# A change to a kernel

A Trainium2 kernel in raw Bass. Each change is traced through the code before it is run; then its result is given, and at the end why.

## The inputs

From the reference program:

~~~python
D_MODEL = 1024
BATCH = 1
SEQ = 256
DEPTH = 2
D_A = 512
CONV_WIDTH = 3
H_B = 4
DK_B = 128
DV_B = 128
D_BK = H_B * DK_B
D_BV = H_B * DV_B
HGRN_CHUNK = 16
G_C = 4
GC_CH = 128
D_C = G_C * GC_CH
SGU_CHUNK = 128
D_FF = 2816
N_EXPERTS = 8
TOP_K = 2
D_FF_EXPERT = 2816
N_DENSE = (DEPTH + 1) // 2
N_MOE = DEPTH // 2
N_IN = 3 * D_A + 2 * D_BK + 2 * D_BV + 2 * D_C + 3 * D_MODEL
EPS = 1e-6
LB_FLOOR = 1e-30
kernel_name = "hybrid_conv_hgrn2_gmlp_moe_adaln"
_drawn_inputs = setup_inputs
def setup_inputs(seed: int = 0) -> dict:
    key = jax.random.key(seed)
    ks = jax.random.split(key, 32)
    f32 = jnp.float32
    def nrm(k, shape, scale):
        return jax.random.normal(k, shape, f32) * scale
    return {
        "x": nrm(ks[0], (BATCH, SEQ, D_MODEL), 1.0),
        "c": nrm(ks[1], (BATCH, D_MODEL), 1.0),
        "ada_w": nrm(ks[2], (DEPTH, D_MODEL, 6 * D_MODEL), D_MODEL ** -0.5),
        "ada_b": nrm(ks[3], (DEPTH, 6 * D_MODEL), 0.02),
        "norm_mix_w": 1.0 + nrm(ks[4], (DEPTH, D_MODEL), 0.02),
        "norm_ffn_w": 1.0 + nrm(ks[5], (DEPTH, D_MODEL), 0.02),
        "w_in": nrm(ks[6], (DEPTH, D_MODEL, N_IN), D_MODEL ** -0.5),
        "conv_w": nrm(ks[7], (DEPTH, CONV_WIDTH, D_A), CONV_WIDTH ** -0.5),
        "hgrn_lb_logits": nrm(ks[8], (DEPTH, D_BK), 0.5),
        "hgrn_norm_w": 1.0 + nrm(ks[9], (DEPTH, D_BV), 0.02),
        "sgu_norm_w": 1.0 + nrm(ks[10], (DEPTH, D_C), 0.02),
        "sgu_w": nrm(ks[11], (DEPTH, G_C, SGU_CHUNK, SGU_CHUNK), SGU_CHUNK ** -0.5),
        "sgu_b": 1.0 + nrm(ks[12], (DEPTH, G_C, SGU_CHUNK), 0.1),
        "w_br_a": nrm(ks[13], (DEPTH, D_A, D_MODEL), D_A ** -0.5),
        "w_br_b": nrm(ks[14], (DEPTH, D_BV, D_MODEL), D_BV ** -0.5),
        "w_br_c": nrm(ks[15], (DEPTH, D_C, D_MODEL), D_C ** -0.5),
        "w_o": nrm(ks[16], (DEPTH, D_MODEL, D_MODEL), D_MODEL ** -0.5),
        "ffn_w1": nrm(ks[17], (N_DENSE, D_MODEL, D_FF), D_MODEL ** -0.5),
        "ffn_w3": nrm(ks[18], (N_DENSE, D_MODEL, D_FF), D_MODEL ** -0.5),
        "ffn_w2": nrm(ks[19], (N_DENSE, D_FF, D_MODEL), D_FF ** -0.5),
        "moe_router_w": nrm(ks[20], (N_MOE, D_MODEL, N_EXPERTS), D_MODEL ** -0.5),
        "moe_router_b": nrm(ks[21], (N_MOE, N_EXPERTS), 0.01),
        "moe_w1": nrm(ks[22], (N_MOE, N_EXPERTS, D_MODEL, D_FF_EXPERT), D_MODEL ** -0.5),
        "moe_w3": nrm(ks[23], (N_MOE, N_EXPERTS, D_MODEL, D_FF_EXPERT), D_MODEL ** -0.5),
        "moe_w2": nrm(ks[24], (N_MOE, N_EXPERTS, D_FF_EXPERT, D_MODEL), D_FF_EXPERT ** -0.5),
        "final_norm_w": 1.0 + nrm(ks[25], (D_MODEL,), 0.02),
    }
def setup_inputs(seed=0):
    import zlib
    import numpy as np
    out = dict(_drawn_inputs(seed))
    spreads = {}
    factors = {'hgrn_lb_logits': 3.821,
     'hgrn_norm_w': 14.009,
     'sgu_norm_w': 17.71,
     'moe_router_b': 33.455,
     'final_norm_w': 7.944,
     'norm_ffn_w': 3.29}
    for name, (base, spread) in spreads.items():
        noise = np.random.default_rng([zlib.crc32(name.encode()), seed]).standard_normal(out[name].shape)
        drawn = base * np.exp(spread * noise) if base else spread * noise
        out[name] = __import__('jax').numpy.asarray(drawn.astype(out[name].dtype))
    for name, factor in factors.items():
        out[name] = (out[name] * factor).astype(out[name].dtype)
    return out
~~~

## The kernel

This version passes the check below. Parts that the changes do not touch are left out, as marked.

~~~python
from contextlib import ExitStack
import concourse.bass as bass
from concourse import mybir
P = 128
F32 = mybir.dt.float32
F32R = mybir.dt.float32r
I32 = mybir.dt.int32
U32 = mybir.dt.uint32
U8 = mybir.dt.uint8
ALU = mybir.AluOpType
ACT = mybir.ActivationFunctionType
AX_X = mybir.AxisListType.X
T = 256
TT = T // P
D = 1024
KD = D // P
HB = 4
# ... lines 18 to 20 left out
DEPTH = 2
# ... lines 22 to 24 left out
CAP = 104
# ... lines 26 to 31 left out
HEAD_GROUPS = ["f", "q", "ab", "ac", "ah", "i", "v", "u", "g"]
BRANCHES = ["a", "c", "b"]
ADA_B, C_ROW, LB_ROW, NA_ROWS = 0, 96, 104, 112
NMIX, NFFN, CONV, HNW, SNW, NB_ROWS = 0, 16, 32, 56, 64, 72
PIECE = 1024
# ... lines 37 to 40 left out
RAW = 11
SPL = 6
AHEAD = SPL - 1
assert NPC % RAW == 0 and NPC % SPL == 0 and NPC % 3 == 0
NADA = 6 * DEPTH
ADA_ORDER = [0, 1, 2, 3, 4, 5, 6, 7, 11, 8, 9, 10]
FFN_ADA = [5, 6, 7, 11]
FFN_TAKE = [4, 4] + [3] * 8 + [0]
# ... lines 49 to 90 left out
EVENTS = event_plan()
UNIT_AT = {k: n for n, (k, _) in enumerate(UNITS)}
EVENT_AT = {k: n for n, (k, _) in enumerate(EVENTS)}
def unit_signals():
    used = direct = 0
    signal = {}
    for key, _ in UNITS:
        kind = key[1] if len(key) == 3 and isinstance(key, tuple) else key[0]
# ... lines 99 to 106 stand in the diff
            signal[key] = ("direct", direct, used)
    return signal, used
SIGNAL, NSPLIT = unit_signals()
USED0 = NSPLIT + 1
def dense_pieces():
    sections = iter(ADA_ORDER)
    out = []
    def section():
# ... lines 115 to 121 stand in the diff
                out += [("split", "w_in", l, q * 256, COLS[g], 512) for q in range(4)]
            else:
                out += [("split", "w_in", l, q * 512, COLS[g] + 256 * j, 256) for j in range(2) for q in range(2)]
        for b in BRANCHES:
            gates = [("split", "w_in", l, q * 512, GATE0[b] + 256 * j, 256) for j in range(4) for q in range(2)]
            if b == BRANCHES[0]:
                out += gates + section()
# ... lines 129 to 136 stand in the diff
                out += [("split", w, 0, q * 512, 256 * pair, 256) for w in ("ffn_w1", "ffn_w3") for q in range(2)]
                out += ada[:FFN_TAKE[pair]]
                ada = ada[FFN_TAKE[pair]:]
            assert not ada
            out += [(("down", f), "ffn_w2", 0, f * P, 0, PIECE) for f in range(NF)]
    assert next(sections, None) is None
    return out
# ... lines 144 to 156 stand in the diff
    out = []
    for n in range(NSPLIT):
        who = "G" if heads_piece(n) or n % 2 else "V"
# ... lines 160 to 164 left out
    return sum(1 for _, w in plan[:upto + 1] if w == who)
def program(nc, x, c, ada_w, ada_b, norm_mix_w, norm_ffn_w, w_in, conv_w, lb_logits, hgrn_norm_w,
# ... lines 167 to 169 left out
    with ExitStack() as ctx:
        def sb(name, shape, dt=F32):
            return ctx.enter_context(nc.sbuf_tensor(name, shape, dt))
        def sem(name):
            return ctx.enter_context(nc.semaphore(name))
        psU = [ctx.enter_context(nc.psum_tensor(f"psU{i}", [P, 512], F32)) for i in range(4)]
        psA = [ctx.enter_context(nc.psum_tensor(f"psA{i}", [P, 512], F32)) for i in range(4)]
        T_BANKS = [psA[2 * (EVENT_AT["gather0"] % 2) + j] for j in range(2)]
# ... lines 178 to 183 stand in the diff
        hidE = sb("hidE", [P, 2, NF, CAP], F32R)
        xE = sb("xE", [P, 2, KD, CAP], F32R)
        sb("spare", [P, max(3 * KD * T - 2 * (NF + KD) * CAP, 0) + 2])
        adacc = sb("adacc", [P, D])
        xT = sb("xT", [P, KD, T])
        sig = sb("sig", [P, 4, 512])
        work = sb("work", [P, 10, 1024])
# ... lines 191 to 195 left out
        mod = sb("mod", [P, DEPTH, 48])
        wm = sb("wm", [P, DEPTH, 2, KD])
        cact = sb("cact", [P, KD])
        lbs = sb("lbs", [P, DEPTH, 3, HB])
        ident = sb("ident", [P, P])
        ones = sb("ones", [P, P])
# ... lines 202 to 218 left out
        FB, KB, QB, GB, QT, KT, ITOK, AB, AC, AH = (work[:, j, :] for j in range(10))
        VTOK, UB, GS, YB, OSQ, OSD = AB, AC, KB, FB, KT, QT
# ... lines 221 to 223 left out
        stackB = merged[:, 1, 0:P]
        wrow = AC.rearrange("p (l g s) -> p l g s", l=DEPTH, g=HB)
        htok = work[:, 0:2, :]
        xtok = work[:, 2:4, :]
        oacc = work[:, 4:6, :]
        ye = work[:, 6, :]
# ... lines 230 to 235 stand in the diff
        s_small = sem("small_loaded")
        s_x = sem("x_loaded")
        s_more = sem("later_small_loaded")
# ... lines 239 to 241 left out
        s_afree = sem("ada_products")
        s_mpc = sem("mod_piece_used")
# ... lines 244 to 246 left out
        s_unit = sem("unit_ready")
        s_uA = sem("act_unit_emptied")
        s_uD = sem("dve_unit_emptied")
        s_ev = sem("event_ready")
# ... lines 251 to 257 left out
        s_xr = sem("normed_chunk_ready")
        s_hh = sem("h_high_ready")
# ... lines 260 to 262 left out
        s_sig = sem("sigmoid_ready")
        s_qk = sem("level_operands_ready")
        s_sc = sem("scores_zeroed")
# ... lines 266 to 271 stand in the diff
        s_items = sem("items_ready")
        s_prob = sem("top2_prob_ready")
        s_zero = sem("expert_buffers_zeroed")
# ... lines 275 to 277 left out
        s_raw = [sem(f"piece{i}_loaded") for i in range(RAW)]
        s_hi = sem("act_high_parts")
        s_lo = {"V": sem("dve_low_parts"), "G": sem("pool_low_parts")}
        s_used = sem("pieces_used")
# ... lines 282 to 294 left out
        stacks = [
# ... lines 296 to 304 left out
        more_small = [
# ... lines 306 to 312 left out
        def _(sp):
            xr = x[0].rearrange("(t p) d -> p t d", p=P)
            sp.dma_start(xrow, xr).then_inc(s_x, 16)
            tensors = {"ada_w": ada_w, "w_in": w_in, "w_o": w_o, "ffn_w1": ffn_w1, "ffn_w3": ffn_w3, "ffn_w2": ffn_w2,
                       "w_br_a": w_br_a, "w_br_b": w_br_b, "w_br_c": w_br_c}
            ordinal = {pos: n for n, pos in enumerate(SPLIT_POS)}
            ada_n = {pos: n for n, pos in enumerate(ADA_POS)}
            def released(pos):
                use = PIECES[pos][0]
# ... lines 322 to 338 stand in the diff
                k = PIECE // cols
                src = tensors[name][l, row:row + k * P, col:col + cols].rearrange("(k p) n -> p k n", p=P)
                sp.dma_start(raw[:, pos % RAW, :].rearrange("p (k n) -> p k n", k=k), src) \
                    .then_inc(s_raw[pos % RAW], 16)
            def item_sources(e):
                w1, w3 = (w[0, bass.ds(e, 1)].rearrange("a d f -> (a d) f") for w in (moe_w1, moe_w3))
                w2 = moe_w2[0, bass.ds(e, 1)].rearrange("a f d -> (a f) d")
                src = []
                for g, tiles in enumerate(GROUPS):
                    k = PIECE // (P * len(tiles))
                    cols = slice(tiles[0] * P, (tiles[-1] + 1) * P)
# ... lines 350 to 352 left out
            def load_piece(n, k, src):
                slot = (RAW0 + n) % RAW
                sp.dma_start(raw[:, slot, :].rearrange("p (k n) -> p k n", k=k), src).then_inc(s_raw[slot], 16)
            def first_pieces(i, e):
                for n, (k, src) in enumerate(item_sources(e)[:RAW]):
                    sp.lower_ap(src)
                    who, count = low_part(NPC - RAW + n)
                    sp.wait_ge(s_lo[who], (i - 1) * LOWS[who] + (LOW0[who] + count))
                    load_piece(n, k, src)
            def other_pieces(i, e):
                for n, (k, src) in list(enumerate(item_sources(e)))[RAW:]:
                    sp.lower_ap(src)
                    who, count = low_part(n - RAW)
                    sp.wait_ge(s_lo[who], i * LOWS[who] + (LOW0[who] + count))
# ... lines 367 to 385 left out
        def _(pool):
# ... lines 387 to 428 left out
            with pool.Fori(0, n_items) as i:
                for n in range(NPC):
                    if low_part(n)[0] == "G":
                        pool.wait_ge(s_hi, i * NPC + (NSPLIT + n + 1))
                        slot = (NSPLIT + n) % SPL
                        pool.tensor_tensor(split[:, slot, 1, :], raw[:, (RAW0 + n) % RAW, :],
                                           split[:, slot, 0, :].bitcast(F32), ALU.subtract).then_inc(s_lo["G"], 1)
        @block.tensor
        def _(pe):
            units, events, pieces, direct = [0], [0], [0], [0]
# ... lines 439 to 454 left out
            def mm(o, a, b, start, stop):
                return pe.matmul(o, a, b, start=start, stop=stop, skip_group_check=True)
            def next_split():
                n = pieces[0]
                pieces[0] += 1
                who, count = LOW[n]
                pe.wait_ge(s_lo[who], count)
                return split[:, n % SPL, 0, :], split[:, n % SPL, 1, :]
            def next_direct():
                pos = DIRECT_POS[direct[0]]
                direct[0] += 1
# ... lines 466 to 474 stand in the diff
                for j in range(2):
                    bank = open_unit(key(j))
                    for q in range(2):
                        w = next_split()
                        for m in range(2):
                            for kk in range(4):
# ... lines 481 to 484 left out
                        last.then_inc(s_used, 1)
                    yield j
            def project_rows(key):
                banks = [open_unit(key(tt)) for tt in range(TT)]
                for q in range(4):
# ... lines 490 to 496 left out
                    last.then_inc(s_used, 1)
                    if q % 2:
                        yield q // 2
            def norm_stat(key, count):
                bank, _ = open_event(key)
# ... lines 502 to 506 left out
                last.then_inc(s_ev, 1)
            def ada_sum(s):
                pe.wait_ge(s_afree, ADA_DONE[s])
                bank, _ = open_event(("ada", s))
                for k in range(KD):
                    last = mm(bank[:, k:k + 1], adacc[:, k * P:(k + 1) * P], ones[:, 0:1], True, True)
                last.then_inc(s_ev, 1)
# ... lines 514 to 525 stand in the diff
                else:
                    pe.wait_ge(s_qk, l * (NLEV - 1) + j)
                banks = open_event((l, "lev", j))
                ks, qs = (KB, QB) if j == 0 else (KT, QT)
                for tt in range(TT if j < NLEV - 1 else 1):
                    for h in range(HB):
# ... lines 532 to 534 left out
                last.then_inc(s_ev, 1)
            def sgu_mix(l):
                pe.wait_ge(s_uD, emptied(UNITS, UNIT_AT[(l, "v", 1)], "D"))
                banks = open_event((l, "sgu"))
                for g in range(HB):
                    for tt in range(TT):
                        col = (g % 2) * T + tt * P
                        last = mm(banks[g // 2][:, col:col + P], VTOK[:, tt * 512 + g * P:tt * 512 + (g + 1) * P],
                                  wT[:, l, g, :], True, True)
                last.then_inc(s_ev, 1)
            def attend(l):
                pe.wait_ge(s_eD, emptied(EVENTS, EVENT_AT[(l, "lev", NLEV - 1)], "D"))
                pe.wait_ge(s_uA, emptied(UNITS, UNIT_AT[(l, "i", 1)], "A"))
                banks = open_event((l, "o"))
                for h in range(HB):
                    v0, v1 = (ITOK[:, tt * 512 + h * P:tt * 512 + (h + 1) * P] for tt in range(TT))
                    col = (h % 2) * T
# ... lines 552 to 555 left out
                last.then_inc(s_ev, 1)
            def head_stat(l):
# ... lines 558 to 561 left out
                last.then_inc(s_ev, 1)
            def mixer(l):
# ... lines 564 to 584 left out
                    if l == 0 and g == "q":
                        turn_gating()
                for n, b in enumerate(BRANCHES):
# ... lines 588 to 621 stand in the diff
                for pair in range(NF // 2):
                    banks = [open_unit(("ffn", 2 * pair + m)) for m in range(2)]
                    for which in range(2):
                        for q in range(2):
                            w = next_split()
# ... lines 627 to 633 left out
                            last.then_inc(s_used, 1)
# ... lines 635 to 642 left out
                for f in range(NF):
# ... lines 644 to 646 left out
                    for m in range(KD):
                        last = mm(four[m // 2][:, (m % 2) * T:(m % 2 + 1) * T], w[:, m * P:(m + 1) * P],
                                  hidden0[:, f, :], f == 0 and m % 2 == 0, f == NF - 1)
                        if f == NF - 1 and m == 3:
                            last.then_inc(s_ev, 1)
                    last.then_inc(s_down if f < NF - 1 else s_ev, 1)
            def turn_gating():
                pe.wait_ge(s_more, 16 * len(more_small))
# ... lines 655 to 732 left out
            with pe.Fori(0, n_items) as i:
# ... lines 734 to 750 left out
                for g, tiles in enumerate(GROUPS):
# ... lines 752 to 758 left out
                    for which in range(2):
                        o = psU[2 * (g % 2) + which][0:CAP, 0:width]
                        per = PIECE // width
# ... lines 762 to 793 left out
        def _(act):
            step = [0]
            def link(ins):
                step[0] += 1
                ins.then_inc(s_a, 1)
                act.wait_ge(s_a, step[0])
            split_now = [0]
            def high_parts(upto):
                for n in range(split_now[0], min(upto, NSPLIT)):
                    pos = SPLIT_POS[n]
                    act.wait_ge(s_raw[pos % RAW], 16 * (pos // RAW + 1))
                    if n >= SPL:
                        act.wait_ge(s_used, n - SPL + 1)
                    copy(split[:, n % SPL, 0, :], raw[:, pos % RAW, :]).then_inc(s_hi, 1)
                split_now[0] = max(split_now[0], min(upto, NSPLIT))
            def unit(key):
# ... lines 810 to 816 stand in the diff
                    high_parts(upto)
                act.wait_ge(s_used if kind == "used" else s_unit, count)
                return psU[UNIT_AT[key] % 4]
            def event(key):
                n = EVENT_AT[key]
                act.wait_ge(s_ev, n + 1)
                return psA[2 * (n % 2)], psA[2 * (n % 2) + 1]
            def copy(o, i):
# ... lines 825 to 833 stand in the diff
            act.wait_ge(s_uA, 5)
            act.activation(cact[:, :], vecs[:, C_ROW:C_ROW + KD], ACT.Sigmoid).then_inc(s_cact, 1)
            act.wait_ge(s_lbsig, 1)
            act.activation(lbs[:, 1, 0, :], lbs[:, 1, 1, :], ACT.Sigmoid).then_inc(s_cact, 1)
            def std(o, i, n):
# ... lines 839 to 848 stand in the diff
                    act.activation(sig[:, j, :], xT[:, 2 * j:2 * j + 2, :].rearrange("p a b -> p (a b)"),
                                   ACT.Square).then_inc(s_sq, 1)
                bank, _ = event((l, "norm2" if second else "norm1"))
                std(rstd[:, :], bank[:, 0:T], D).then_inc(s_eA, 1)
                high_parts(used + SPL)
                for k in range(KD):
                    act.wait_ge(s_xr, KD * (2 * l + second) + k + 1)
                    sh = 24 * second + k
                    experts = (l, second) == (1, 1)
                    dst = merged[:, k, :] if experts else hS[:, 0, k, :]
                    ins = act.activation(dst, merged[:, k, :], ACT.Identity, bias=mod[:, l, sh:sh + 1])
                    if k % 2:
                        ins.then_inc(s_hh, 1)
            def half(buf, j):
# ... lines 863 to 868 stand in the diff
                            continue
                        bank = unit((l, g, j))
                        if g == "f":
                            act.activation(half(FB, j), bank[:, :], ACT.Sigmoid)
                            act.activation(half(KB, j), bank[:, :], ACT.Sigmoid, scale=-1.0).then_inc(s_uA, 1)
                        elif g in ("q", "g"):
# ... lines 875 to 878 left out
                        else:
                            if g == "u" and j == 0:
                                act.wait_ge(s_y, 3 * l + 1)
                            copy(half({"ab": AB, "ac": AC, "i": ITOK, "u": UB}[g], j), bank[:, :]).then_inc(s_uA, 1)
# ... lines 883 to 890 left out
                for n, b in enumerate(BRANCHES):
                    for j in range(4):
                        bank = unit((l, "gate" + b, j))
                        if n == 0:
                            act.wait_ge(s_uD, emptied(UNITS, UNIT_AT[(l, "g", 1)], "D"))
                        elif n == 1:
                            act.wait_ge(s_uD, emptied(UNITS, UNIT_AT[(l, "ya", j)], "D"))
# ... lines 898 to 903 stand in the diff
                bank = unit(("ffn", f))
                act.activation(sig[:, f % 4, 0:T], bank[:, 0:T], ACT.Sigmoid).then_inc(s_sig, 1)
            mixer(1)
# ... lines 907 to 909 left out
            for key, dst in (("htok", htok), ("xtok", xtok)):
                for j in range(4):
                    copy(dst[:, j // 2, (j % 2) * 512:(j % 2 + 1) * 512], unit((key, j))[:, :]).then_inc(s_uA, 1)
            for j in range(2):
                copy(g2bc[:, j * 512:(j + 1) * 512], unit(("g2", j))[:, :]).then_inc(s_uA, 1)
# ... lines 915 to 925 left out
            with act.Fori(0, n_items) as i:
                def sigmoid_rows(g):
                    width = len(GROUPS[g]) * P
                    act.wait_ge(s_used, i * NPC + (USED0 + G_W1[g]))
# ... lines 930 to 936 left out
                for n in range(NPC):
                    pos = RAW0 + n
# ... lines 939 to 952 left out
            act.wait_ge(s_used, n_items * NPC + USED0)
            expert_rows()
            for tt in range(TT):
                act.wait_ge(s_fst, tt + 1)
                act.activation(work[:, 8 + tt, :], oacc[:, tt, :], ACT.Square, accum_out=vst[:, tt:tt + 1]).then_inc(s_a, 1)
# ... lines 958 to 961 left out
        def _(dve):
            step = [0]
            def link(ins):
                step[0] += 1
                ins.then_inc(s_v, 1)
# ... lines 967 to 969 left out
            def low_parts(upto):
                for n in range(split_now[0], min(upto, NSPLIT)):
                    if LOW[n][0] == "V":
                        dve.wait_ge(s_hi, n + 1)
                        TTN(split[:, n % SPL, 1, :], raw[:, SPLIT_POS[n] % RAW, :],
                            split[:, n % SPL, 0, :].bitcast(F32), ALU.subtract).then_inc(s_lo["V"], 1)
                split_now[0] = max(split_now[0], min(upto, NSPLIT))
            def unit(key):
                kind, count, used = SIGNAL[key]
# ... lines 979 to 986 stand in the diff
                return psU[UNIT_AT[key] % 4]
            def unit_done(key):
                dve.wait_ge(s_uD, emptied(UNITS, UNIT_AT[key], "D"))
            def event(key):
                n = EVENT_AT[key]
                dve.wait_ge(s_ev, n + 1)
                return psA[2 * (n % 2)], psA[2 * (n % 2) + 1]
            TTN, TS, STT = dve.tensor_tensor, dve.tensor_scalar, dve.scalar_tensor_tensor
# ... lines 995 to 1013 left out
            TTN(lbs[:, 1, 1, :], vecs[:, LB_ROW + HB:LB_ROW + 2 * HB], vecs[:, LB_ROW:LB_ROW + HB],
                ALU.subtract).then_inc(s_lbsig, 1)
# ... lines 1016 to 1023 left out
            def product(s, k):
                n = ADA_DONE[s] - KD + k
                pos = ADA_POS[n]
                dve.wait_ge(s_raw[pos % RAW], 16 * (pos // RAW + 1))
                if k == 0:
                    if s > 1:
                        before = [t for t in ADA_ORDER if t != 1]
                        dve.wait_ge(s_ev, EVENT_AT[("ada", before[before.index(s) - 1])] + 1)
                    TS(adacc[:, :], raw[:, pos % RAW, :], cact[:, 0:1], None, ALU.mult).then_inc(s_afree, 1)
                else:
                    dve.wait_ge(s_afree, n)
                    STT(adacc[:, :], raw[:, pos % RAW, :], cact[:, k:k + 1], adacc[:, :], ALU.mult, ALU.add).then_inc(s_afree, 1)
            def modulate(s):
                l, part = s // 6, s % 6
                bank, _ = event(("ada", s))
                dst = mod[:, l, 8 * part:8 * part + 8]
                TTN(dst, bank[:, 0:KD], vecs[:, ADA_B + 8 * s:ADA_B + 8 * s + 8], ALU.add).then_inc(s_eD, 1)
                if part in (1, 4):
                    second = part // 4
                    dve.wait_ge(s_eD, emptied(EVENTS, EVENT_AT[("ada", s)], "D"))
                    w = BV + (NFFN if second else NMIX) + KD * l
                    STT(wm[:, l, second, :], dst, 1.0, vecs[:, w:w + KD], ALU.add, ALU.mult).then_inc(s_mod, 1)
            def norm(l, second):
                dve.wait_ge(s_eA, emptied(EVENTS, EVENT_AT[(l, "norm2" if second else "norm1")], "A"))
                link(dve.reciprocal(rstd[:, :], rstd[:, :]))
                dve.wait_ge(s_mod, 2 * l + 1 + second)
                settle()
# ... lines 1051 to 1061 stand in the diff
                    if k % 2:
                        ins.then_inc(s_h, 1)
                    else:
                        link(ins)
            def half(buf, j):
                return buf[:, j * 512:(j + 1) * 512]
            def prepare(l, j):
                h = 2 ** (j - 1)
                F, G, q, k, qt, kt = (b.rearrange("p (n c h) -> p n c h", c=2, h=h) for b in (FB, GB, QB, KB, QT, KT))
                if j > 1:
                    dve.wait_ge(s_ev, EVENT_AT[(l, "lev", j - 1)] + 1)
                settle()
                if j == 1:
                    link(dve.tensor_copy(kt[:, :, 0, :], k[:, :, 0, :]))
                else:
                    link(TTN(kt[:, :, 0, :], k[:, :, 0, :], G[:, :, 0, :], ALU.mult))
                TTN(qt[:, :, 1, :], q[:, :, 1, :], F[:, :, 1, :], ALU.mult).then_inc(s_qk, 1)
                if j == NLEV - 1:
                    return
                n = 1024 // (2 * h)
                if j == 1:
                    link(dve.tensor_copy(G[:, :, 0, :], F[:, :, 1, :]))
                else:
                    link(TTN(G[:, :, 0, :], G[:, :, 0, :], F[:, :, 1, h - 1:h].to_broadcast([P, n, h]), ALU.mult))
                settle()
                dve.wait_ge(s_qk, l * (NLEV - 1) + j)
                link(TTN(F[:, :, 1, :], F[:, :, 1, :], F[:, :, 0, h - 1:h].to_broadcast([P, n, h]), ALU.mult))
            def keep_scores(l, j):
# ... lines 1090 to 1092 left out
                else:
                    dve.wait_ge(s_eD, emptied(EVENTS, EVENT_AT[(l, "lev", j - 1)], "D"))
                if j == NLEV - 1:
                    ins = dve.tensor_copy(sc[:, 2, :, :].rearrange("p h t -> p (h t)"), banks[0][:, :])
                else:
                    m = masks[:, j:j + 1, :].to_broadcast([P, HB, P])
                    for tt in range(TT):
                        ins = dve.copy_predicated(sc[:, tt, :, :], m, banks[tt][:, :].rearrange("p (h t) -> p h t", h=HB))
                ins.then_inc(s_eD, 1)
            def gated(l, g, j, dst):
                bank = unit((l, g, j))
                dve.wait_ge(s_sig, SIG0[l] + {"q": 0, "g": 2}[g] + j + 1)
                TTN(half(dst, j), sig[:, j, :], bank[:, :], ALU.mult).then_inc(s_uD, 1)
            SIG0 = [0, 4 + NF]
            def turn_gating():
                for l in range(DEPTH):
                    bank = unit(("wt", l))
                    for g in range(HB):
                        ins = TTN(wT[:, l, g, :], bank[:, g * P:(g + 1) * P], tri[:, :], ALU.mult)
# ... lines 1112 to 1125 stand in the diff
                    dve.wait_ge(s_uA, emptied(UNITS, UNIT_AT[(l, "f", h // 2)], "A"))
                    o = slice(h * T, (h + 1) * T)
                    link(TS(FB[:, o], FB[:, o], lbs[:, l, 1, h:h + 1], lbs[:, l, 2, h:h + 1], ALU.mult, ALU.add))
                    link(TS(KB[:, o], KB[:, o], lbs[:, l, 1, h:h + 1], None, ALU.mult))
# ... lines 1130 to 1138 left out
                for j in range(2):
                    bank = unit((l, "ah", j))
                    dve.wait_ge(s_uA, emptied(UNITS, UNIT_AT[(l, "ac", j)], "A"))
                    TTN(half(AC, j), half(AC, j), bank[:, :], ALU.mult).then_inc(s_uD, 1)
# ... lines 1143 to 1149 left out
                for back in (1, 2):
                    settle()
                    for cc in range(4):
                        w = cw + 4 * back + cc
                        link(STT(y[:, cc, back:T], z[:, cc, 0:T - back], vecs[:, w:w + 1], y[:, cc, back:T],
                                 ALU.mult, ALU.add))
                settle()
                TTN(AH, AH, AB, ALU.mult).then_inc(s_y, 1)
# ... lines 1158 to 1163 stand in the diff
                    link(dve.reciprocal(vst[:, 4 + j:5 + j], vst[:, 2 + j:3 + j]))
                    settle()
# ... lines 1166 to 1173 stand in the diff
                banks = event((l, "sgu"))
                for g in range(HB):
                    w = BV + SNW + HB * l + g
                    ins = STT(YB[:, g * T:(g + 1) * T].rearrange("p (n t) -> p n t", n=TT),
# ... lines 1178 to 1181 left out
                ins.then_inc(s_eD, 1)
                dve.wait_ge(s_eD, emptied(EVENTS, EVENT_AT[(l, "sgu")], "D"))
                dve.wait_ge(s_uA, emptied(UNITS, UNIT_AT[(l, "u", 1)], "A"))
                TTN(UB, UB, YB, ALU.mult).then_inc(s_y, 1)
                def ada_section(n, ks=range(KD)):
                    gates = SIGNAL[(l, "gate" + BRANCHES[n], 0)][2] - 2
                    for k in ks:
                        low_parts(gates + k + 1)
                        product(6 * l + 2 + n, k)
                gated(l, "g", 0, GS)
                dve.wait_ge(s_eA, emptied(EVENTS, EVENT_AT[(l, "ostat")], "A"))
# ... lines 1193 to 1195 left out
                dve.wait_ge(s_y, 3 * l + 2)
                banks = event((l, "o"))
                link(TTN(half(YB, 0), half(OSD, 0), banks[0][:, :], ALU.mult))
                TTN(half(YB, 1), half(OSD, 1), banks[1][:, :], ALU.mult).then_inc(s_eD, 1)
                settle()
                dve.wait_ge(s_eD, emptied(EVENTS, EVENT_AT[(l, "o")], "D"))
                unit_done((l, "g", 1))
                for h in range(HB):
                    w = BV + HNW + HB * l + h
# ... lines 1205 to 1214 stand in the diff
                        bank = unit((l, "y" + b, j))
                        dve.wait_ge(s_uA, emptied(UNITS, UNIT_AT[(l, "gate" + b, j)], "A"))
                        m = merged[:, 2 * j:2 * j + 2, :].rearrange("p a b -> p (a b)")
                        if n == 0:
                            TTN(m, sig[:, j, :], bank[:, :], ALU.mult).then_inc(s_uD, 1)
                        else:
                            TTN(sig[:, j, :], sig[:, j, :], bank[:, :], ALU.mult).then_inc(s_uD, 1)
                            unit_done((l, "y" + b, j))
# ... lines 1223 to 1228 stand in the diff
                for j in range(4):
                    bank = unit((l, "wo", j))
                    for m in range(2):
                        ch = 2 * j + m
                        ins = STT(xT[:, ch, :], bank[:, m * T:(m + 1) * T], mod[:, l, 16 + ch:17 + ch], xT[:, ch, :],
                                  ALU.mult, ALU.add)
                        if m:
                            ins.then_inc(s_uD, 1)
                        else:
                            link(ins)
                modulate(6 * l + 4)
# ... lines 1240 to 1247 stand in the diff
                bank = unit(("ffn", f))
                dve.wait_ge(s_sig, 4 + f + 1)
                link(TTN(sig[:, f % 4, 0:T], sig[:, f % 4, 0:T], bank[:, 0:T], ALU.mult))
                settle()
                TTN(hidden0[:, f, :], sig[:, f % 4, 0:T], bank[:, T:2 * T], ALU.mult).then_inc(s_uD, 1)
# ... lines 1253 to 1260 left out
            dve.wait_ge(s_eD, emptied(EVENTS, EVENT_AT[("ada", 11)], "D"))
            for e in range(2):
                banks = event(f"down{e}")
                for m in range(4):
                    ch = 4 * e + m
                    ins = STT(xT[:, ch, :], banks[m // 2][:, (m % 2) * T:(m % 2 + 1) * T],
                              mod[:, 0, 40 + ch:41 + ch], xT[:, ch, :], ALU.mult, ALU.add)
                    if m == 3:
                        ins.then_inc(s_eD, 1)
# ... lines 1270 to 1272 left out
            dve.wait_ge(s_eD, emptied(EVENTS, EVENT_AT["down1"], "D"))
# ... lines 1274 to 1279 left out
            TTN(pair(LG), bank[:, 0:2 * NE].rearrange("p (t e) -> p t e", t=TT),
                rtb[:, :].rearrange("p (a e) -> p a e", a=1).to_broadcast([P, TT, NE]), ALU.add).then_inc(s_uD, 1)
# ... lines 1282 to 1316 left out
            src, shift = 2, 1
            while shift < NO:
                dst = 4 if src == 3 else 3
# ... lines 1320 to 1322 left out
                src, shift = dst, 2 * shift
# ... lines 1324 to 1341 left out
            def select(row, last):
# ... lines 1343 to 1354 left out
                for tt in range(TT):
                    link(TS(sel[:, 0, tt, :], slots[:, :], cur[:, 4 + tt:5 + tt], None, ALU.is_equal))
                    ins = TS(sel[:, 1, tt, :], slots[:, :], cur[:, 4 + tt:5 + tt], cur[:, tt:tt + 1],
# ... lines 1358 to 1361 left out
            for ch in range(KD):
                ins = TS(g2col[:, ch * P:(ch + 1) * P], ones[:, :], mod[:, 1, 40 + ch:41 + ch], None, ALU.mult)
# ... lines 1364 to 1379 left out
            with dve.Fori(0, n_items) as i:
# ... lines 1381 to 1387 left out
                def hidden_rows(g):
                    width = len(GROUPS[g]) * P
                    one = psU[2 * (g % 2)][0:CAP, 0:width]
# ... lines 1391 to 1473 left out
~~~

## The check

Each version is built for the chip and then run in the instruction-level simulator with its race detector on. The run must end, and the outputs must be finite and agree with the reference within bounds. A version can fail by a data race, a semaphore race, a deadlock, NaN or inf, wrong values, a read of memory that it has not written, or a refusal by the build. The simulator fills memory that was never written with NaN and refuses most reads of bytes that still belong to an earlier tile.

## Change 1, to the kernel above

~~~diff
--- before.py
+++ after.py
@@ -99,8 +99,8 @@
         if kind in ("i", "v", "ffn"):
             used += 4 if key[-1] % 2 == 0 else 0
             signal[key] = ("used", used, used)
-        elif kind in HEAD_GROUPS or kind in ("gatea", "gateb", "gatec"):
-            used += 2
+        elif kind in HEAD_GROUPS or kind in ("gatea", "gateb", "gatec", "wo", "ya", "yb", "yc"):
+            used += 1 if kind[0] == "y" else 2
             signal[key] = ("used", used, used)
         else:
             direct += 1
@@ -115,7 +115,7 @@
         s = next(sections)
         return [(("ada", k), "ada_w", s // 6, k * P, (s % 6) * D, PIECE) for k in range(KD)]
     for zero, one in zip(section(), section()):
-        out += [zero, (("mod", one[0][1]),) + one[1:]]
+        out += [zero, (("mod", one[0][1] // 2),) + one[1:] if one[0][1] % 2 else (("ada1",) + one[0][1:],) + one[1:]]
     for l in range(DEPTH):
         for g in HEAD_GROUPS:
             if g in ("i", "v"):
@@ -129,8 +129,8 @@
             else:
                 for gate, ada in zip(gates, section()):
                     out += [gate, ada]
-            out += [(("direct", (l, "y" + b, 3)), "w_br_" + b, l, q * P, 0, PIECE) for q in range(4)]
-        out += [(("direct", (l, "wo", j)), "w_o", l, q * 512, 256 * j, 256) for j in range(4) for q in range(2)]
+            out += [("split", "w_br_" + b, l, 0, 256 * j, 256) for j in range(4)]
+        out += [("split", "w_o", l, q * 512, 256 * j, 256) for j in range(4) for q in range(2)]
         if l == 0:
             ada = sum((section() for _ in FFN_ADA), [])
             for pair in range(NF // 2):
@@ -144,13 +144,14 @@
 PIECES = dense_pieces()
 RAW0 = len(PIECES)
 SPLIT_POS = [pos for pos, p in enumerate(PIECES) if p[0] == "split"]
-ADA_POS = [pos for pos, p in enumerate(PIECES) if p[0][0] == "ada"]
+ADA_POS = [pos for pos, p in enumerate(PIECES) if p[0][0] in ("ada", "ada1")]
 MOD_POS = [pos for pos, p in enumerate(PIECES) if p[0][0] == "mod"]
-ADA_DONE = {s: KD * (n + 1) for n, s in enumerate(s for s in ADA_ORDER if s != 1)}
-DIRECT_POS = [pos for pos, p in enumerate(PIECES) if p[0][0] in ("direct", "down")]
-assert len(SPLIT_POS) == NSPLIT and len(ADA_POS) == (NADA - 1) * KD
+START_ADA = KD * 3 // 2
+ADA_DONE = {s: START_ADA + KD * n for n, s in enumerate(s for s in ADA_ORDER if s != 1)}
+DIRECT_POS = [pos for pos, p in enumerate(PIECES) if p[0][0] == "down"]
+assert len(SPLIT_POS) == NSPLIT and len(ADA_POS) == NADA * KD - KD // 2
 def heads_piece(n):
-    per = 4 * (len(HEAD_GROUPS) + 2 * len(BRANCHES))
+    per = 4 * (len(HEAD_GROUPS) + 3 * len(BRANCHES) + 2)
     return n % (per + 2 * NF) < 4 * len(HEAD_GROUPS)
 def low_owners():
     count = {"V": 0, "G": 0}
@@ -178,6 +179,7 @@
         Y_BANKS = [psA[2 * ((EVENT_AT["gather0"] + 1) % 2) + j] for j in range(2)]
         raw = sb("raw", [P, RAW, PIECE])
         split = sb("split", [P, SPL, 2, PIECE], F32R)
+        yS = sb("yS", [P, 2, HB, T], F32R)
         with ExitStack() as dense:
             hS = dense.enter_context(nc.sbuf_tensor("hS", [P, 2, KD, T], F32R))
             merged = dense.enter_context(nc.sbuf_tensor("merged", [P, KD, T], F32))
@@ -230,6 +232,7 @@
         scf = sc[:, :, :, :].rearrange("p a b c -> p (a b c)")
         gwT = scf[:, 0:2 * T].rearrange("p (a t) -> p a t", t=T)
         sel = scf[:, 2 * T:2 * T + 4 * CAP].rearrange("p (a t s) -> p a t s", a=2, t=TT)
+        ada1 = work[:, 9, :]
         g2bc = work[:, 7, :]
         g2col = work[:, 8, :]
         fwbc = adacc[:, :]
@@ -266,6 +269,10 @@
         s_vst = sem("v_stat_ready")
         s_osq = sem("o_squares_ready")
         s_y = sem("branch_input_ready")
+        s_yh = sem("branch_input_high")
+        s_yl = sem("branch_input_low")
+        s_mh = sem("merged_high")
+        s_ml = sem("merged_low")
         s_mg = sem("merged_ready")
         s_sel = sem("selection_ready")
         s_gw = sem("gate_rows_ready")
@@ -322,17 +329,15 @@
                 if use == "split":
                     who, count = LOW[ordinal[pos]]
                     sp.wait_ge(s_lo[who], count)
-                elif use[0] == "ada":
+                elif use[0] in ("ada", "ada1"):
                     sp.wait_ge(s_afree, ada_n[pos] + 1)
                 elif use[0] == "mod":
-                    last = use[1] == KD - 1
-                    sp.wait_ge(s_ev if last else s_mpc, EVENT_AT[("ada", 1)] + 1 if last else use[1] + 1)
-                elif use[0] == "direct":
-                    sp.wait_ge(s_unit, SIGNAL[use[1]][1])
+                    sp.wait_ge(s_mpc, use[1] + 1)
                 elif use[1] < NF - 1:
                     sp.wait_ge(s_down, use[1] + 1)
                 else:
                     sp.wait_ge(s_ev, EVENT_AT["down1"] + 1)
+            sp.wait_ge(s_small, 16 * len(stacks))
             for pos, (_, name, l, row, col, cols) in enumerate(PIECES):
                 if pos >= RAW:
                     released(pos - RAW)
@@ -466,9 +471,9 @@
                 pe.wait_ge(s_raw[pos % RAW], 16 * (pos // RAW + 1))
                 return raw[:, pos % RAW, :]
             PASSES = ((0, 0), (0, 1), (1, 0))
-            def tile(o, w, k, cols, first, end):
+            def tile(o, w, k, cols, first, end, x=None):
                 for wp, hp in PASSES:
-                    last = mm(o, w[wp][:, cols:cols + P], hS[:, hp, k, :], first and (wp, hp) == PASSES[0],
+                    last = mm(o, w[wp][:, cols:cols + P], (x or hS)[:, hp, k, :], first and (wp, hp) == PASSES[0],
                               end and (wp, hp) == PASSES[-1])
                 return last
             def project(key, chunk=None):
@@ -514,12 +519,16 @@
             def ada_direct():
                 bank, _ = open_event(("ada", 1))
                 pe.wait_ge(s_afree, 1)
-                for k, pos in enumerate(MOD_POS):
+                for n, pos in enumerate(MOD_POS):
                     pe.wait_ge(s_raw[pos % RAW], 16 * (pos // RAW + 1))
                     for m in range(KD):
-                        last = mm(bank[:, m:m + 1], raw[:, pos % RAW, m * P:(m + 1) * P], cact[:, k:k + 1],
-                                  k == 0 and m == 0, k == KD - 1)
-                    last.then_inc(s_mpc if k < KD - 1 else s_ev, 1)
+                        last = mm(bank[:, m:m + 1], raw[:, pos % RAW, m * P:(m + 1) * P], cact[:, 2 * n + 1:2 * n + 2],
+                                  n == 0 and m == 0, False)
+                    last.then_inc(s_mpc, 1)
+                pe.wait_ge(s_afree, START_ADA)
+                for m in range(KD):
+                    last = mm(bank[:, m:m + 1], ada1[:, m * P:(m + 1) * P], ones[:, 0:1], False, True)
+                last.then_inc(s_ev, 1)
             def level(l, j):
                 if j == 0:
                     pe.wait_ge(s_uD, emptied(UNITS, UNIT_AT[(l, "q", 1)], "D"))
@@ -588,34 +597,32 @@
                     for gg in range(2):
                         for _ in project(lambda j: (l, "gate" + b, 2 * gg + j)):
                             pass
-                    src = {"a": AH, "c": UB, "b": YB}[b]
-                    pe.wait_ge(s_y, 3 * l + {"a": 1, "c": 2, "b": 3}[b])
-                    ws = None
                     for j in range(4):
                         bank = open_unit((l, "y" + b, j))
-                        ws = ws or [next_direct() for _ in range(4)]
+                        if j == 0:
+                            pe.wait_ge(s_yl, 3 * l + n + 1)
+                        w = next_split()
                         for m in range(2):
                             for k in range(4):
-                                col = (2 * j + m) * P
-                                last = mm(bank[:, m * T:(m + 1) * T], ws[k][:, col:col + P],
-                                          src[:, k * T:(k + 1) * T], k == 0, k == 3)
-                        last.then_inc(s_unit, 1)
+                                last = tile(bank[:, m * T:(m + 1) * T], w, k, k * 256 + m * P,
+                                            m == 0 and k == 0, k == 3, yS)
+                        last.then_inc(s_used, 1)
                     if n < 2:
                         ada_sum(6 * l + 2 + n)
                 def chunk_m(k):
                     if k % 2 == 0:
-                        pe.wait_ge(s_mg, 8 * l + 4 + k // 2 + 1)
+                        pe.wait_ge(s_ml, 4 * l + k // 2 + 1)
                 for j in range(4):
                     bank = open_unit((l, "wo", j))
                     for q in range(2):
-                        w = next_direct()
+                        w = next_split()
                         for m in range(2):
                             for kk in range(4):
                                 if j == 0 and m == 0:
                                     chunk_m(4 * q + kk)
-                                last = mm(bank[:, m * T:(m + 1) * T], w[:, kk * 256 + m * P:kk * 256 + (m + 1) * P],
-                                          merged[:, 4 * q + kk, :], q == 0 and m == 0 and kk == 0, q == 1 and kk == 3)
-                    last.then_inc(s_unit, 1)
+                                last = tile(bank[:, m * T:(m + 1) * T], w, 4 * q + kk, kk * 256 + m * P,
+                                            q == 0 and m == 0 and kk == 0, q == 1 and kk == 3)
+                        last.then_inc(s_used, 1)
                 ada_sum(6 * l + 4)
                 norm_stat((l, "norm2"), 2 * l + 2)
             def dense_ffn():
@@ -810,7 +817,7 @@
                 kind, count, used = SIGNAL[key]
                 upto = used + AHEAD
                 if "gate" in str(key):
-                    upto = min(upto, SIGNAL[key[0], key[1], 3][2])
+                    upto = min(upto, SIGNAL[key[0], key[1], 3][2] + (3 if key[1] == "gatea" else 4))
                 elif key[0] == "ffn":
                     upto = min(used + 4, SIGNAL["ffn", NF - 1][2])
                 if used:
@@ -825,9 +832,6 @@
                 return act.activation(o, i, ACT.Copy)
             for dst, src in stacks:
                 act.dma_start(dst, src).then_inc(s_small, 16)
-            act.wait_ge(s_x, 16)
-            for dst, src in more_small:
-                act.dma_start(dst, src).then_inc(s_more, 16)
             for j in range(4):
                 copy(xT[:, 2 * j:2 * j + 2, :].rearrange("p a b -> p (a b)"), unit(("x", j))[:, :]).then_inc(s_uA, 1)
             copy(vecs[:, :], unit(("vec", 0))[:, 0:NA_ROWS + NB_ROWS]).then_inc(s_uA, 1)
@@ -839,10 +843,11 @@
                 return act.activation(o, i, ACT.Sqrt, scale=1.0 / n, bias=eps[:, :])
             def norm(l, second):
                 used = SIGNAL[l, "wo", 3][2] if second else SIGNAL["ffn", NF - 1][2] if l else 0
-                if used:
+                if l and not second:
                     high_parts(used + 4)
                 for j in range(4):
                     if second:
+                        high_parts(SIGNAL[l, "wo", j][2] + AHEAD)
                         act.wait_ge(s_uD, emptied(UNITS, UNIT_AT[(l, "wo", j)], "D"))
                     elif l and j % 2 == 0:
                         act.wait_ge(s_eD, emptied(EVENTS, EVENT_AT[f"down{j // 2}"], "D"))
@@ -863,6 +868,9 @@
                 return buf[:, j * 512:(j + 1) * 512]
             def mixer(l):
                 norm(l, 0)
+                if l == 0:
+                    for dst, src in more_small:
+                        act.dma_start(dst, src).then_inc(s_more, 16)
                 for g in HEAD_GROUPS:
                     for j in range(2):
                         if g == "ah":
@@ -898,6 +906,15 @@
                         else:
                             act.wait_ge(s_mg, 8 * l + j + 1)
                         act.activation(sig[:, j, :], bank[:, :], ACT.Sigmoid).then_inc(s_uA, 1)
+                        if j == 0:
+                            act.wait_ge(s_y, 3 * l + {"a": 1, "c": 2, "b": 3}[b])
+                            src = {"a": AH, "c": UB, "b": YB}[b]
+                            copy(yS[:, 0, :, :].rearrange("p a b -> p (a b)"), src).then_inc(s_yh, 1)
+                high_parts(SIGNAL[l, "gateb", 3][2] + 4 + 4)
+                for j in range(4):
+                    act.wait_ge(s_mg, 8 * l + 4 + j + 1)
+                    copy(hS[:, 0, 2 * j:2 * j + 2, :].rearrange("p a b -> p (a b)"),
+                         merged[:, 2 * j:2 * j + 2, :].rearrange("p a b -> p (a b)")).then_inc(s_mh, 1)
                 norm(l, 1)
             mixer(0)
             for f in range(NF):
@@ -979,8 +996,6 @@
                 upto = used + AHEAD - 1
                 if key[0] == "ffn":
                     upto = min(upto, SIGNAL["ffn", NF - 1][2])
-                elif key[1] == "yb" or (key[1] == "ya" and key[2] < 3):
-                    upto = used
                 if used:
                     low_parts(upto)
                 dve.wait_ge(s_used if kind == "used" else s_unit, count)
@@ -1051,11 +1066,14 @@
                 for k in range(KD):
                     STT(merged[:, k, :], xT[:, k, :], wm[:, l, second, k:k + 1], rstd[:, :], ALU.mult,
                         ALU.mult).then_inc(s_xr, 1)
-            def norm_low(l, second):
-                for k in range(KD):
-                    if k % 2 == 0:
-                        dve.wait_ge(s_hh, 4 * (2 * l + second) + k // 2 + 1)
-                        dve.wait_ge(s_xr, KD * (2 * l + second) + k + 2)
+                    if k in (3, 5, 7) and (l, second) != (1, 1):
+                        norm_low(l, second, k - 3)
+                if (l, second) != (1, 1):
+                    norm_low(l, second, KD - 2)
+            def norm_low(l, second, first):
+                dve.wait_ge(s_hh, 4 * (2 * l + second) + first // 2 + 1)
+                dve.wait_ge(s_xr, KD * (2 * l + second) + first + 2)
+                for k in (first, first + 1):
                     sh = 24 * second + k
                     ins = STT(hS[:, 1, k, :], merged[:, k, :], mod[:, l, sh:sh + 1], hS[:, 0, k, :].bitcast(F32),
                               ALU.add, ALU.subtract)
@@ -1112,14 +1130,23 @@
                     ins.then_inc(s_uD, 1)
             def mixer(l):
                 if l == 0:
-                    for k in range(KD):
-                        product(0, k)
+                    for n in range(START_ADA):
+                        k, which = 2 * (n // 3) + (n % 3) // 2, n % 3 % 2
+                        pos = ADA_POS[n]
+                        assert PIECES[pos][0] == (("ada", "ada1")[which], k)
+                        dve.wait_ge(s_raw[pos % RAW], 16 * (pos // RAW + 1))
+                        out_, src = (adacc[:, :], ada1)[which], raw[:, pos % RAW, :]
+                        if k == 0:
+                            ins = TS(out_, src, cact[:, 0:1], None, ALU.mult)
+                        else:
+                            dve.wait_ge(s_afree, n - (0, 2, 1)[n % 3])
+                            ins = STT(out_, src, cact[:, k:k + 1], out_, ALU.mult, ALU.add)
+                        ins.then_inc(s_afree, 1)
                     modulate(1)
                     modulate(0)
                     norm(l, 0)
                 else:
                     norm(l, 0)
-                norm_low(l, 0)
                 settle()
                 link(dve.memset(GB, 1.0))
                 for h in range(HB):
@@ -1158,6 +1185,7 @@
                 keep_scores(l, 5)
                 prepare(l, 7)
                 keep_scores(l, 6)
+                prepare(l, 8)
                 for j in range(2):
                     bank = unit((l, "v", j))
                     dve.wait_ge(s_vst, 2 * l + j + 1)
@@ -1166,8 +1194,6 @@
                     if j == 0:
                         dve.wait_ge(s_y, 3 * l + 1)
                     TS(half(VTOK, j), bank[:, :], vst[:, 4 + j:5 + j], None, ALU.mult).then_inc(s_uD, 1)
-                    if j == 0:
-                        prepare(l, 8)
                     keep_scores(l, 7 + j)
                 settle()
                 dve.wait_ge(s_qk, (l + 1) * (NLEV - 1))
@@ -1205,10 +1231,23 @@
                     o = slice(h * T, (h + 1) * T)
                     ins = STT(YB[:, o], YB[:, o], vecs[:, w:w + 1], GS[:, o], ALU.mult, ALU.mult)
                 ins.then_inc(s_y, 1)
+                low_parts(SIGNAL[l, "gatea", 3][2])
+                def branch_low(n):
+                    dve.wait_ge(s_yh, 3 * l + n + 1)
+                    src = {"a": AH, "c": UB, "b": YB}[BRANCHES[n]]
+                    TTN(yS[:, 1, :, :].rearrange("p a b -> p (a b)"), src,
+                        yS[:, 0, :, :].rearrange("p a b -> p (a b)").bitcast(F32), ALU.subtract).then_inc(s_yl, 1)
+                def merged_low(j):
+                    dve.wait_ge(s_mh, 4 * l + j + 1)
+                    TTN(hS[:, 1, 2 * j:2 * j + 2, :], merged[:, 2 * j:2 * j + 2, :],
+                        hS[:, 0, 2 * j:2 * j + 2, :].bitcast(F32), ALU.subtract).then_inc(s_ml, 1)
+                branch_low(0)
                 ada_section(0, range(4))
                 for n, b in enumerate(BRANCHES):
                     if n:
-                        ada_section(n)
+                        ada_section(n, range(4))
+                        branch_low(n)
+                        ada_section(n, range(4, KD))
                     for j in range(4):
                         if n == 0:
                             ada_section(n, [4 + j])
@@ -1223,6 +1262,10 @@
                             if n == 2:
                                 dve.wait_ge(s_mg, 8 * l + j + 1)
                             TTN(m, m, sig[:, j, :], ALU.add).then_inc(s_mg, 1)
+                            if n == 2 and j:
+                                merged_low(j - 1)
+                            if n == 2 and j == 3:
+                                merged_low(3)
                     if n < 2:
                         modulate(6 * l + 2 + n)
                 dve.wait_ge(s_eD, emptied(EVENTS, EVENT_AT[("ada", 6 * l + 2)], "D"))
@@ -1240,8 +1283,6 @@
                 settle()
                 unit_done((l, "wo", 3))
                 norm(l, 1)
-                if l == 0:
-                    norm_low(l, 1)
             mixer(0)
             done = 0
             for f in range(NF):
~~~

### Trace

1. Hunks in order.
- `unit_signals`: the y and `wo` units move from `s_unit` to `s_used` (+1 and +2).
- `dense_pieces`: odd k of section 1 becomes `mod` k//2, even k becomes `ada1`. The branch and `w_o` pieces become split pieces.
- `ADA_POS`, `START_ADA`, `ADA_DONE`, `DIRECT_POS` and `heads_piece` are renumbered.
- New buffer `yS` (8 KiB per partition), alias `ada1 = work[:, 9, :]`, and four semaphores.
- SP: `released` is rewritten and a wait on `s_small` is added.
- PE: `tile` gains `x`. `ada_direct`, the y units and `wo` are rewritten.
- ACT: gate caps, a moved `more_small`, new copies to `yS` and `hS`, `high_parts` in `norm`.
- DVE: `norm_low` is inlined, the start products are new, `prepare(l, 8)` moves up, and `branch_low` and `merged_low` are new.

2. Piece counts. Per layer: 36 head, 24 gate, 12 y, 8 `wo` = 80 = 4*(9+9+2). Layer 0 adds 44 ffn pieces, so NSPLIT = 204 and the period of 124 in `heads_piece` fits. A y piece has 256 columns and k = 1024/256 = 4 row blocks, which is D_A = 512. The `wo` pieces come j outer, q inner, as PE takes them. Total pieces are unchanged, so RAW0 is too. `ADA_POS` has 8 + 4 + 80 = 92 = 96 - 4 entries.

3. Start products. `ADA_POS` order is ada 0, ada1 0, ada 1, ada 2, ada1 2, ada 3. The formula gives n=0:(0,0), 1:(0,1), 2:(1,0), 3:(2,0), 4:(2,1), 5:(3,0); the assert holds through n=11, (7,0). Is each accumulator's previous write awaited? n=2 waits 1 (write 0), n=3 waits 3 (write 2), n=4 waits 2 (write 1), n=5 waits 4 (write 3). All exact. The next section starts at n = 20-8 = 12.

4. `ada_direct`. Odd k uses `cact[:, 2 * n + 1:2 * n + 2]`; even k arrives through `ada1`, after `pe.wait_ge(s_afree, START_ADA)`. Only n=0, m=0 starts, so the other columns overwrite on clear bits and then add, as the Trainium skill's PSUM page states for `first_mm`. `s_mpc` counts 1..4 and SP asks `use[1] + 1`. Loading position 14 needs mod 0, which PE consumes without DVE's end: no cycle. `ada1` is AH; DVE overwrites AH only after `modulate(1)` has its event. Earlier `work` users are left out in part, but products need `cact`, which follows `act.wait_ge(s_uA, 5)`.

5. `yS` hazards. ACT writes the high part for c after `unit((l, "gatec", 0))`, that is `s_used` >= 50; PE finished ya at 48, and ya itself waited `s_yl` >= 1, so DVE's read of the high half is over. DVE writes the low half after `s_yh`. `s_y` 3l+1, +2, +3 are the producers of AH, UB and YB. Ordered.

6. Does split run-ahead deadlock around gatea? Let G be the raw position of piece 36: gates G..G+7, ada G+8..G+15, ya G+16..G+19. ACT: j=0 `high_parts(43)`; j=1 to 45; j=2 to 47, the cap 44+3. Piece 46 at G+18 needs release of G+7, piece 43, owned by Pool. Piece 47 at G+19 would need an ada product, and the cap excludes it. DVE's `low_parts(44)` needs V pieces up to 42, and `s_hi` 43 comes at j=0. Then `branch_low(0)` gets `s_yh` from j=0. Closed.

7. ya0 on DVE: `low_parts(49)` includes V piece 48, so `s_hi` 49. ACT at gatec0 reaches 48 when G+9 is released (product k=1, done) and `s_used` >= 43. ya2 asks piece 50 at G+24, released by product k=5, made at ya1. Good.

8. gatec: ACT's `high_parts(55)` ends at piece 54, G+32, needing product(3,0) at G+21 and `s_used` >= 49. DVE makes products 0..3 before `branch_low(1)`, and piece 48 is already low. ACT then reaches `s_yh` 2. The later half asks V pieces 52 and 54, both high already. gateb is the same shifted by 12: piece 66 needs product(4,0), also before `branch_low(2)`.

9. After gateb: `high_parts(76)`. Piece 75 needs `s_used` >= 70, which is yb1. DVE reaches `merged_low(0)` after yb1 and waits `s_mh` 1; PE's yb1 uses Pool's piece 69 and a bank ACT emptied, so 70 comes. `s_mg` 5..8 feed `s_mh` 1..4, then `s_ml` 1..4 and `chunk_m`. ACT overwrites `hS` only after `s_mg` 5, past gateb's last read at 68.

10. `wo`: `used` is 74, 76, 78, 80. ACT j=0 goes to 79 (piece 78 needs 73, wo0 q0). DVE wo1 asks piece 78, wo2 asks 80, which ACT's j=1 `high_parts(81)` makes after only wo0 is emptied. wo3 asks 82, made at j=2 with `s_used` >= 77. No cycle. In layer 1 both caps stop at 204.

11. `norm_low` at k=3,5,7 and the end covers pairs 0,2,4,6; it waits `s_hh` and `s_xr` +2, already issued. ACT before it needs at most piece 85, `s_used` >= 80, all of `wo`. (1,1) is skipped, as ACT writes `merged` there.

12. `prepare(l, 8)` before v0 waits level 7's event. The v banks were those of ah, already emptied by DVE; pieces 24..27 were made high at the i units. If level 7 followed the opening of g0 (v0's bank), it would block. PE's interleave is left out, so nothing is shown against it. It writes KT/QT, not VTOK.

13. `more_small` is issued after `norm(0, 0)`; PE's `turn_gating` waits `s_more`, and norm needs no such data in the printed lines. SP's `s_small` wait depends on unconditional ACT DMAs.

14. Legality and space. `yS` and `hS` are F32R, written by ACT and DVE in matching shapes, with bitcasts on reads. `tile` starts only at m=0, k=0, clearing the whole bank; the m=1 columns overwrite. Space: visible large tensors, `yS` included, reach about 195,000 bytes against 208 KiB; the rest is left out, so the total cannot be formed.

15. Every printed count closes. The riskiest new access is ACT's overwrite of `yS[:, 0]` for the next branch, closed by the `s_used` wait in `unit`. What remains is the unseen level interleave and the space. A pass is expected.

Verdict before the run: it passes the check (chance of passing: 77 in 100).

### Result

The version passed the check.

## Why change 1 passed

A near version failed with a data race:

~~~text
RaceCondition: Single-core race (core 0)
READ(adacc) without proper synchronization with prior op WRITE(adacc) which is DVE instruction #31, but this READ is only synchronized with DVE instructions through #30.
[cut]
~~~

From that version to this one:

~~~diff
--- before.py
+++ after.py
@@ -1140,5 +1140,5 @@
                             ins = TS(out_, src, cact[:, 0:1], None, ALU.mult)
                         else:
-                            dve.wait_ge(s_afree, n - (2 if which else 1))
+                            dve.wait_ge(s_afree, n - (0, 2, 1)[n % 3])
                             ins = STT(out_, src, cact[:, k:k + 1], out_, ALU.mult, ALU.add)
                         ins.then_inc(s_afree, 1)
~~~

The easiest place to break is the new start loop on DVE. It interleaves two accumulators, `adacc` and `ada1`, in a period of three: adacc, ada1, adacc. All twelve steps increment one counter, `s_afree`, so step m's write is confirmed at value m+1.

The distance back to the same accumulator's last write varies. Step 2 must wait for 1 (step 0), step 3 for 3 (step 2), step 4 for 2 (step 1) and step 5 for 4 (step 3). `n - (0, 2, 1)[n % 3]` gives exactly 1, 3, 2, 4, and the pattern repeats through n=11.

The near version used `n - (2 if which else 1)`. At n=3, 6 and 9 two adacc steps are adjacent, and it waited for 2, 5 and 8 where 3, 6 and 9 are needed. The message fits: adacc is read after the write of DVE instruction #31 while only #30 is covered. The first such pair is likely step 2's write and step 3's read; the message does not number the reader.

The message supplies the rule that queue order on DVE is not enough. The Trainium skill's VectorE page agrees: the drain does not make a same-engine read-after-write safe, and an unguarded next op can read a stale tail. The arithmetic comes from the code.

On a chip. No chip run of this version is shown, and a pass in the simulator leaves that open.

The trace in hindsight. Step 3 decided it: it ran the waits for n=2 to 5 and compared each with the count of the accumulator's previous write, which is the fault that the near version's run shows. Step 12 left the order of levels against g0 open because PE's interleave is left out, and step 14 left the SBUF total open; the clean build and run settle both for the simulator. Step 4's view of earlier users of `work` also rested partly on left-out lines. The trace named no second fault.

To carry over. When two accumulators are interleaved on one engine under one completion counter, compute for every phase of the interleave the count confirming the same accumulator's last write, including the phase where its steps become adjacent.
